# A change to a kernel

A Trainium2 kernel in raw Bass. Each change is traced through the code before it is run; then its result is given, and at the end why.

## The inputs

From the reference program:

~~~python
D_MODEL = 1024
BATCH = 1
SEQ = 2048
DEPTH = 1
SSM_WIDTH = D_MODEL // 2
SSM_GROUP = 16
SSM_GROUPS = SSM_WIDTH // SSM_GROUP
SSM_STATE = 64
SB_HEAD_DIM = 64
SB_WIDTH = D_MODEL // 2
SB_HEADS = SB_WIDTH // SB_HEAD_DIM
MIX_WIDTH = SSM_WIDTH + SB_WIDTH
IN_WIDTH = SSM_WIDTH + 3 * SB_WIDTH
Q_BLOCK = 128
MEM_LEN = 256
XA_HEADS = 4
XA_HEAD_DIM = 128
XA_WIDTH = XA_HEADS * XA_HEAD_DIM
D_FF = 4 * D_MODEL
NORM_EPS = 1e-6
DT_MIN = 1e-3
DT_MAX = 1e-1
kernel_name = "hymba_s5_stickbreaking_block"
_drawn_inputs = setup_inputs
def setup_inputs(seed: int = 0) -> dict:
    key = jax.random.key(seed)
    ks = jax.random.split(key, 32)
    def nrm(k, shape, scale):
        return jax.random.normal(k, shape, jnp.float32) * scale
    def gain(k, shape):
        return 1.0 + 0.01 * jax.random.normal(k, shape, jnp.float32)
    L = DEPTH
    n = jnp.arange(SSM_STATE, dtype=jnp.float32)
    return {
        "x": nrm(ks[0], (BATCH, SEQ, D_MODEL), 1.0),
        "mem": nrm(ks[1], (BATCH, MEM_LEN, D_MODEL), 1.0),
        "g_mix": gain(ks[2], (L, D_MODEL)),
        "w_in": nrm(ks[3], (L, D_MODEL, IN_WIDTH), D_MODEL ** -0.5),
        "ssm_a_re": -0.5 + 0.01 * jax.random.normal(ks[4], (L, SSM_GROUPS, SSM_STATE), jnp.float32),
        "ssm_a_im": jnp.pi * n + 0.01 * jax.random.normal(ks[5], (L, SSM_GROUPS, SSM_STATE), jnp.float32),
        "ssm_log_dt": jax.random.uniform(ks[6], (L, SSM_GROUPS), jnp.float32, math.log(DT_MIN), math.log(DT_MAX)),
        "ssm_b_re": nrm(ks[7], (L, SSM_GROUPS, SSM_STATE, SSM_GROUP), (2 * SSM_GROUP) ** -0.5),
        "ssm_b_im": nrm(ks[8], (L, SSM_GROUPS, SSM_STATE, SSM_GROUP), (2 * SSM_GROUP) ** -0.5),
        "ssm_c_re": nrm(ks[9], (L, SSM_GROUPS, SSM_GROUP, SSM_STATE), 0.5),
        "ssm_c_im": nrm(ks[10], (L, SSM_GROUPS, SSM_GROUP, SSM_STATE), 0.5),
        "ssm_d": nrm(ks[11], (L, SSM_WIDTH), 1.0),
        "ssm_w_glu": nrm(ks[12], (L, SSM_WIDTH, SSM_WIDTH), SSM_WIDTH ** -0.5),
        "sb_g_q": gain(ks[13], (L, SB_HEAD_DIM)),
        "sb_g_k": gain(ks[14], (L, SB_HEAD_DIM)),
        "g_out_ssm": gain(ks[15], (L, SSM_WIDTH)),
        "g_out_sb": gain(ks[16], (L, SB_WIDTH)),
        "w_out": nrm(ks[17], (L, MIX_WIDTH, D_MODEL), MIX_WIDTH ** -0.5),
        "g_xa": gain(ks[18], (L, D_MODEL)),
        "g_mem": gain(ks[19], (L, D_MODEL)),
        "xa_w_q": nrm(ks[20], (L, D_MODEL, XA_WIDTH), D_MODEL ** -0.5),
        "xa_w_kv": nrm(ks[21], (L, D_MODEL, 2 * XA_WIDTH), D_MODEL ** -0.5),
        "xa_g_q": gain(ks[22], (L, XA_HEAD_DIM)),
        "xa_g_k": gain(ks[23], (L, XA_HEAD_DIM)),
        "xa_w_o": nrm(ks[24], (L, XA_WIDTH, D_MODEL), XA_WIDTH ** -0.5),
        "g_mlp": gain(ks[25], (L, D_MODEL)),
        "w_up": nrm(ks[26], (L, D_MODEL, D_FF), D_MODEL ** -0.5),
        "w_down": nrm(ks[27], (L, D_FF, D_MODEL), D_FF ** -0.5),
    }
def setup_inputs(seed=0):
    import zlib
    import numpy as np
    out = dict(_drawn_inputs(seed))
    spreads = {}
    factors = {'g_mix': 6.438,
     'ssm_a_re': 8.0,
     'sb_g_q': 8.0,
     'sb_g_k': 8.0,
     'g_out_ssm': 8.0,
     'g_out_sb': 8.0,
     'g_xa': 8.0,
     'g_mem': 8.0,
     'xa_g_q': 8.0,
     'xa_g_k': 8.0,
     'g_mlp': 7.411}
    for name, (base, spread) in spreads.items():
        noise = np.random.default_rng([zlib.crc32(name.encode()), seed]).standard_normal(out[name].shape)
        drawn = base * np.exp(spread * noise) if base else spread * noise
        out[name] = __import__('jax').numpy.asarray(drawn.astype(out[name].dtype))
    for name, factor in factors.items():
        out[name] = (out[name] * factor).astype(out[name].dtype)
    return out
~~~

## The kernel

This version passes the check below. Parts that the changes do not touch are left out, as marked.

~~~python
import math
from contextlib import ExitStack, contextmanager
from concourse import mybir
F32 = mybir.dt.float32
F32R = mybir.dt.float32r
BF16 = mybir.dt.bfloat16
I32 = mybir.dt.int32
ALU = mybir.AluOpType
ACT = mybir.ActivationFunctionType
AX_X = mybir.AxisListType.X
P = 128
BANK = 512
# ... lines 13 to 28 left out
SUB = P // SSM_GROUP
CHUNKS = SEQ // SUB
DMA = 16
class Tally:
    def __init__(self, sem, per, lead=2):
        self.sem, self.per, self.lead = sem, per, lead
# ... lines 35 to 41 left out
    def sem(name):
        used.append(nc.alloc_semaphore(name=prefix + name))
        return used[-1]
# ... lines 45 to 49 left out
        self.eng, self.sem, self.base, self.n = eng, sem, 0, 0
# ... lines 51 to 62 left out
    for _ in range(3):
# ... lines 64 to 76 left out
        def sb(name, shape, dt=F32):
            return ctx.enter_context(nc.sbuf_tensor("p_" + name, shape, dt))
        def ps(name, shape):
            return ctx.enter_context(nc.psum_tensor("p_" + name, shape, F32))
        sem = ctx.enter_context(semaphores(nc, "p_"))
        w_hi = sb("w_hi", [P, KC, 2048], F32R)
        w_lo = sb("w_lo", [P, KC, 2048], F32R)
        ident = sb("ident", [P, P])
# ... lines 85 to 110 left out
        squared = Tally(sem("squared"), 2)
# ... lines 112 to 423 left out
    part = (n // 4 + 1) % 4
# ... lines 425 to 438 left out
def stick_breaking(nc, q_dram, k_dram, v_dram, yt_dram, ahead):
# ... lines 440 to 451 left out
    with ExitStack() as ctx:
        def sb(name, shape, dt=F32):
            return ctx.enter_context(nc.sbuf_tensor("a_" + name, shape, dt))
        sem = ctx.enter_context(semaphores(nc, "a_"))
# ... lines 456 to 460 left out
        on = [sb(f"on{b}", [P, WIDE]) for b in range(ONS)]
# ... lines 462 to 464 left out
        one = sb("one", [P, 1])
        ident = sb("ident", [P, P])
# ... lines 467 to 470 left out
        y_ps = [ctx.enter_context(nc.psum_tensor(f"a_ps_y{b}", [P, BANK], F32)) for b in range(2)]
# ... lines 472 to 481 left out
        scanned = sem("scanned")
# ... lines 483 to 487 left out
        y_copied = sem("y_copied")
        groups = [(m, t0, min(4, (s[4] - s[3]) // P - t0)) for m, s in enumerate(SLOTS)
# ... lines 490 to 503 left out
        def _(sp):
# ... lines 505 to 544 left out
        def _(pool):
# ... lines 546 to 561 left out
        def _(act):
            def sigmoids(m):
                s, a, i, k0, k1, first, last = SLOTS[m]
# ... lines 565 to 570 left out
            def copies(m):
                for g in range(first_group[m], first_group[m + 1]):
                    if by_act[g]:
                        _, t0, n = groups[g]
# ... lines 575 to 577 left out
                        act.activation(wt[m % WTS][:, t0:t0 + n, :], wt_ps[g % 2][:, 0:n * P].rearrange("p (t q) -> p t q", q=P),
                                       ACT.Copy).then_inc(copied_a, 1)
# ... lines 580 to 585 left out
        def _(dve):
# ... lines 587 to 589 left out
            dve.memset(one[:, :], 1.0).then_inc(ones_ready, 1)
# ... lines 591 to 594 left out
            def scan(m):
                s, a, i, k0, k1, first, last = SLOTS[m]
                at = SEQ - (i + 1) * P
                dve.wait_ge(sig_off, m + 1)
                if blocks_of[m] >= 2:
                    dve.wait_ge(weighed, final_slot[blocks_of[m] - 2] + 1)
                if not first:
                    dve.wait_ge(scanned, m - 1)
                dve.tensor_tensor_scan(left[a][i % 2][:, at + k0:at + k1][:, ::-1], z_ps[m % 2][:, 0:k1 - k0][:, ::-1],
                                       one[:, 0:1].to_broadcast([P, k1 - k0]),
                                       1.0 if first else left[a][i % 2][:, at + k1:at + k1 + 1],
                                       ALU.mult, ALU.bypass).then_inc(scanned, 1)
            def copies(m):
                for g in range(first_group[m], first_group[m + 1]):
                    if not by_act[g]:
                        _, t0, n = groups[g]
# ... lines 611 to 616 left out
            def copy_y(m):
                s, a, i, k0, k1, first, last = SLOTS[m]
                if last:
                    part = s * 4 + i // 4
                    dve.wait_ge(gathered, m + 1)
                    if part >= 2:
                        dve.wait_ge(y_stored[part % 2], part // 2 * 2 * DMA)
                    dve.tensor_copy(yt[a][:, part % 2, i % 4 * P:(i % 4 + 1) * P], y_ps[a][0:HEAD, 0:P]).then_inc(y_copied, 1)
# ... lines 625 to 632 left out
        def _(pe):
            pe.wait_ge(constants, 5)
            pe.wait_ge(ones_ready, 11)
            def score(m):
                s, a, i, k0, k1, first, last = SLOTS[m]
# ... lines 638 to 641 left out
                if m >= 2:
                    pe.wait_ge(scanned, m - 1)
# ... lines 644 to 659 left out
            def turn(m):
                pe.wait_ge(weighed, m + 1)
                for g in range(first_group[m], first_group[m + 1]):
                    _, t0, n = groups[g]
# ... lines 664 to 669 left out
            def gather(m):
                s, a, i, k0, k1, first, last = SLOTS[m]
                wait_copied(pe, first_group[m + 1] - 1)
                if first:
                    if i in (0, BLOCKS // 2):
                        pe.wait_ge(v_loaded[i // (BLOCKS // 2)], (s + 1) * 2 * DMA)
                    wait(pe, y_copied, 2 * (blocks_of[m] - 1) + a + 1)
# ... lines 677 to 691 left out
                if m >= GATHER_LAG:
                    gather(m - GATHER_LAG)
def ssm_scan(nc, a_re, a_im, log_dt, b_re, b_im, c_re, c_im, u_dram, y_dram):
# ... lines 695 to 701 stand in the diff
        def ps(name, shape):
            return ctx.enter_context(nc.psum_tensor("s_ps_" + name, shape, F32))
# ... lines 704 to 791 stand in the diff
                    sp.dma_start(y_dram[g * C:(g + 1) * C, :, :].rearrange("c l n -> l c n"), y[p % 2][:, i, :]
                                 ).then_inc(y_stored[p % 2], DMA)
            for b in range(2):
                sp.wait_ge(y_stored[b], PAIRS * DMA)
        @block.gpsimd
# ... lines 797 to 866 stand in the diff
            def tt(out, a, b, op):
                link(dve.tensor_tensor(out, a, b, op))
            def ts(out, a, x, op0, y_=None, op1=ALU.bypass):
# ... lines 870 to 876 stand in the diff
                ts(k, k, ROUND, ALU.subtract)
                stt(r, k, -0.693359375, ALU.mult, x, ALU.add)
                stt(r, k, 2.12194440e-4, ALU.mult, r, ALU.add)
# ... lines 880 to 882 left out
                ts(out, out, 1.0, ALU.add)
                ts(k.bitcast(I32), k, 127.0, ALU.add, 8388608.0, ALU.mult)
                tt(out, out, k, ALU.mult)
# ... lines 886 to 895 stand in the diff
            tt(num[:, 4, :], lam[:, 1, :], step, ALU.mult)
            ts(k_, num[:, 4, :], 1.0 / (2 * math.pi), ALU.mult, ROUND, ALU.add)
            ts(k_, k_, ROUND, ALU.subtract)
            stt(r_, k_, -6.28125, ALU.mult, num[:, 4, :], ALU.add)
            stt(r_, k_, -TWO_PI_MID, ALU.mult, r_, ALU.add)
            stt(r_, k_, -TWO_PI_LOW, ALU.mult, r_, ALU.add)
# ... lines 902 to 907 stand in the diff
            tt(abar[:, 0, :], e_, num[:, 9, :], ALU.mult)
            stt(abar[:, 1, :], num[:, 6, :], sgn[:, 0:1], ALU.mult, e_, ALU.mult)
# ... lines 910 to 921 left out
            tt(num[:, 13, :], num[:, 13, :], num[:, 14, :], ALU.subtract)
            tt(coef[:, 1, :], num[:, 13, :], num[:, 12, :], ALU.mult)
# ... lines 924 to 934 stand in the diff
                over = b[:, None, :, :].to_broadcast([P, n, 2, G])
                exchanged = b[:, ::-1, :][:, None, :, :].to_broadcast([P, n, 2, G])
                both(dve.tensor_tensor(straight, a, over, ALU.mult), dve.tensor_tensor(crossed, a, exchanged, ALU.mult))
                both(dve.tensor_tensor(out[:, :, 0, :], straight[:, :, 0, :], straight[:, :, 1, :], ALU.subtract),
                     dve.tensor_tensor(out[:, :, 1, :], crossed[:, :, 0, :], crossed[:, :, 1, :], ALU.add))
            m = 1
# ... lines 941 to 1065 stand in the diff
    ROWS = 512
    TILES = ROWS // P
    NF = SSM_WIDTH // P
# ... lines 1069 to 1071 left out
    def __init__(self, nc, ctx, x, u_dram, y_ssm_dram, d_skip, w_glu, g_ssm, g_sb, w_out):
        def sb(name, *shape):
            return ctx.enter_context(nc.sbuf_tensor("n_" + name, [P, *shape], F32))
# ... lines 1075 to 1085 left out
    def load_uy(self, sp, c, which, done):
        src, dst = ((self.u_dram, self.u), (self.y_ssm_dram, self.y))[which]
        for f in range(self.NF):
            sp.dma_start(dst[:, f, :].rearrange("p (l n) -> p l n", l=SUB),
                         src[f * P:(f + 1) * P, :, c * self.NCH:(c + 1) * self.NCH]).then_inc(done, DMA)
# ... lines 1091 to 1093 left out
    def load_weights(self, sp, n, done):
        if n < self.W_GLU:
            src = self.w_glu.rearrange("(k p) f -> p k f", p=P)[:, 2 * n:2 * n + 2, :]
        else:
            k = n - self.W_GLU
            src = self.w_out[k * P:(k + 1) * P, :].rearrange("p (o f) -> p o f", o=2)
        sp.dma_start(self.raw(n), src).then_inc(done, DMA)
    def load_first(self, sp, done):
        self.load_uy(sp, 0, 0, done)
        self.load_uy(sp, 0, 1, done)
        for src, dst in self.vectors:
            with self.nc.allow_non_contiguous_dma(reason="512 single values"):
                sp.dma_start(dst, src.rearrange("(k p) -> p k", p=P)).then_inc(done, DMA)
# ... lines 1107 to 1111 left out
def mix_heads(nc, first, yt_dram, x1_dram):
    ROWS, TILES, NF, RAW, W_GLU = first.ROWS, first.TILES, first.NF, first.RAW, first.W_GLU
    STEPS = SEQ // ROWS
    PRODUCTS = 2 * TILES
    with ExitStack() as ctx:
        def sb(name, shape, dt=F32):
            return ctx.enter_context(nc.sbuf_tensor("m_" + name, shape, dt))
        def ps(name, shape):
            return ctx.enter_context(nc.psum_tensor("m_ps_" + name, shape, F32))
        sem = ctx.enter_context(semaphores(nc, "m_"))
# ... lines 1122 to 1144 left out
        consts = sem("consts")
# ... lines 1146 to 1148 left out
        dve_link = sem("dve_link")
# ... lines 1150 to 1169 left out
        added = Tally(sem("added"), PRODUCTS)
# ... lines 1171 to 1176 left out
        def w_piece(n):
            if n < W_GLU:
                rows = slice(2 * n, 2 * n + 2)
# ... lines 1180 to 1184 left out
        def _(sp):
# ... lines 1186 to 1228 left out
        def _(pool):
# ... lines 1230 to 1247 left out
        def _(act):
# ... lines 1249 to 1355 left out
            def add(c, i, count=None):
                half, j = i // TILES, i % TILES
                if i == 0:
                    dve.wait_ge(normed.sem, normed.at(c, 1))
                if half == 0:
                    dve.wait_ge(x_loaded[j], count)
                else:
                    dve.wait_ge(added.sem, added.at(c, j + 1))
                dve.wait_ge(made.sem, made.at(c, i + 1))
                dve.scalar_tensor_tensor(xt[:, j, :], mix_ps[i % 2][:, :], norm[:, half, j:j + 1], xt[:, j, :],
                                         ALU.mult, ALU.add).then_inc(added.sem, 1)
# ... lines 1367 to 1442 left out
        def sb(name, shape, dt=F32):
            return ctx.enter_context(nc.sbuf_tensor("x_" + name, shape, dt))
        def ps(name, shape):
            return ctx.enter_context(nc.psum_tensor("x_ps_" + name, shape, F32))
        sem = ctx.enter_context(semaphores(nc, "x_"))
# ... lines 1448 to 1454 left out
        ident = sb("ident", [P, P])
# ... lines 1456 to 1487 left out
        consts = sem("consts")
        params_in = sem("params_in")
# ... lines 1490 to 1493 left out
        dve_link = sem("dve_link")
# ... lines 1495 to 1513 left out
        x_normed, h_low, qt_ready, q_normed, o_low, maxed, p_scaled, added = [
            tally(n) for n in ("x_normed", "h_low", "qt_ready", "q_normed", "o_low", "maxed", "p_scaled", "added")]
# ... lines 1516 to 1535 left out
        def pipeline(eng, stage, lags, before, link=None):
# ... lines 1537 to 1899 left out
        def sb(name, shape, dt=F32):
            return ctx.enter_context(nc.sbuf_tensor("f_" + name, shape, dt))
        def ps(name, shape):
            return ctx.enter_context(nc.psum_tensor("f_ps_" + name, shape, F32))
        sem = ctx.enter_context(semaphores(nc, "f_"))
# ... lines 1905 to 1918 left out
        ident = sb("ident", [P, P])
# ... lines 1920 to 1923 left out
        consts = sem("consts")
        g_in = sem("g_in")
        dve_link = sem("dve_link")
# ... lines 1927 to 1945 left out
        added = Tally(sem("added"), TILES)
# ... lines 1947 to 2092 left out
            def add(b, t, first, chunk):
                dve.wait_ge(down_made.sem, down_made.at(b, t + 1))
                dve.wait_ge(added.sem, added.at(b - 1, t + 1))
                dve.wait_ge(y_loaded[t], (chunk + 1) * DMA)
                dve.tensor_tensor(y[:, t, :], down_ps[t % 2][:, :], y[:, t, :], ALU.add).then_inc(added.sem, 1)
# ... lines 2098 to 2226 left out
        first = MixInputs(nc, ctx, t["x"], u, y_ssm, t["ssm_d"], t["ssm_w_glu"], t["g_out_ssm"], t["g_out_sb"], t["w_out"])
# ... lines 2228 to 2249 left out
~~~

## The check

Each version is built for the chip and then run in the instruction-level simulator with its race detector on. The run must end, and the outputs must be finite and agree with the reference within bounds. A version can fail by a data race, a semaphore race, a deadlock, NaN or inf, wrong values, a read of memory that it has not written, or a refusal by the build. The simulator fills memory that was never written with NaN and refuses most reads of bytes that still belong to an earlier tile.

## Change 1, to the kernel above

~~~diff
--- before.py
+++ after.py
@@ -695,7 +695,10 @@
     PC = SSM_STATE
     G = SSM_GROUPS
     C = SSM_GROUP
-    LEVELS = int(math.log2(CHUNKS))
+    PAIRS = G // 2
+    LO = 64
+    ROUND = 12582912.0
+    US, TS, VS, SS, RS = 3, 3, 3, 3, 3
     with ExitStack() as ctx:
         def sb(name, shape, dt=F32):
             return ctx.enter_context(nc.sbuf_tensor("s_" + name, shape, dt))
@@ -704,88 +707,105 @@
         sem = ctx.enter_context(semaphores(nc, "s_"))
         ident = sb("ident", [P, P])
         swap = sb("swap", [P, P])
+        sgn = sb("sgn", [P, 1])
         a_rows = sb("a_rows", [G, 2, 2, PC])
         lam = sb("lam", [P, 2, G])
         dt = sb("dt", [P, G])
         num = sb("num", [P, 16, G])
-        sgn = sb("sgn", [P, 1])
         abar = sb("abar", [P, 2, G])
         coef = sb("coef", [P, 2, G])
         pw = sb("pw", [P, SUB + 1, 2, G])
-        dbl = sb("dbl", [P, LEVELS, 2, G])
+        rho = sb("rho", [P, G])
+        turn8 = sb("turn8", [P, 2, G])
+        turn64 = sb("turn64", [P, 2, G])
+        turn128 = sb("turn128", [P, 2, G])
+        unit = sb("unit", [P, 4, G])
         b_in = sb("b_in", [P, 2, G, C])
         bb = sb("bb", [P, 2, G, C])
         c_rows = sb("c_rows", [P, 4, 3, PC])
         cc = sb("cc", [P, 2, G * C])
-        t_in = sb("t_in", [P, G, SUB, C])
+        scratch = sb("scratch", [P, 2, G * C])
+        cross = scratch[:, 0, :].rearrange("p (n a g) -> p n a g", a=2, g=G)
+        wide = sb("wide", [P, G * P])
+        kern = wide[0:C, :].rearrange("p (g s) -> p g s", g=G)
+        low = sb("low", [P, 2, G, LO])
+        mat_in = sb("mat_in", [P, G, P])
+        mat_in_j = sb("mat_in_j", [P, G, P])
         mat_out = sb("mat_out", [P, G, SUB + 1, C])
-        mat_in = sb("mat_in", [P, G, P])
-        kern = sb("kern", [C, G, P])
+        mat_out_j = sb("mat_out_j", [P, G, SUB * C])
+        t_in = mat_out_j[:, :, :].rearrange("p g (l c) -> p g l c", c=C)
         mat_within = sb("mat_within", [P, G, P])
-        scratch = sb("scratch", [P, G, C])
-        pool_scratch = [sb(f"pool_scratch{i}", [P, G, C]) for i in range(2)]
-        cross = scratch[:, :, :].rearrange("p g c -> p (g c)").rearrange("p (n a g) -> p n a g", a=2, g=G)
-        scratch2 = sb("scratch2", [P, G, C])
-        u = sb("u", [P, G, CHUNKS])
-        a_mat = [sb(f"a_mat{b}", [P, 2, LEVELS, P]) for b in range(4)]
-        turned_part = sb("turned_part", [P, LEVELS, P])
-        plain_part = [sb(f"plain_part{b}", [P, LEVELS, P]) for b in range(2)]
-        s = [sb(f"s{b}", [P, 2, CHUNKS]) for b in range(4)]
-        y = [sb(f"y{b}", [P, 2, CHUNKS]) for b in range(2)]
-        bank = [ps(f"bank{i}", [P, BANK]) for i in range(8)]
+        u = sb("u", [P, US, 8, CHUNKS])
+        table = [sb(f"table{i}", [P, 2, 2, CHUNKS]) for i in range(TS)]
+        part = sb("part", [P, 2, 2, CHUNKS // 2])
+        tilted = [sb(f"tilted{i}", [P, 2, CHUNKS]) for i in range(2)]
+        sigma = [sb(f"sigma{i}", [P, 2, CHUNKS]) for i in range(SS)]
+        s_cos = [sb(f"s_cos{i}", [P, 2, CHUNKS]) for i in range(RS)]
+        s_sin = [sb(f"s_sin{i}", [P, 2, CHUNKS]) for i in range(RS)]
+        y = [sb(f"y{i}", [P, 2, CHUNKS]) for i in range(2)]
+        v_ps = [ps(f"v{i}", [P, BANK]) for i in range(VS)]
+        j_ps = [ps(f"j{i}", [P, BANK]) for i in range(2)]
+        y_ps = [ps(f"y{i}", [P, BANK]) for i in range(2)]
+        o_ps = ps("o", [P, BANK])
         consts = sem("consts")
         params_in = sem("params_in")
         u_in = sem("u_in")
         dve_link = sem("dve_link")
         params_turned = sem("params_turned")
-        params_read = sem("params_read")
         angles = sem("angles")
         sines = sem("sines")
-        powers = sem("powers")
         in_rows = sem("in_rows")
         out_rows = sem("out_rows")
-        out_rows_p = sem("out_rows_p")
         in_turned = sem("in_turned")
         in_copied = sem("in_copied")
         kern_made = sem("kern_made")
         kern_copied = sem("kern_copied")
+        crossed_made = sem("crossed_made")
+        crossed_copied = sem("crossed_copied")
+        low_ready = sem("low_ready")
         cleared = sem("cleared")
         within_in = sem("within_in")
-        PAIRS = G // 2
-        plain_ready = sem("plain_ready")
-        turned_ready = sem("turned_ready")
-        a_ready = sem("a_ready")
+        part_ready = sem("part_ready")
+        low_copied = sem("low_copied")
+        grown = sem("grown")
         v_made = sem("v_made")
-        term_made = [sem(f"term_made{i}") for i in range(2)]
-        s_ready = [sem(f"s_ready{i}") for i in range(2)]
+        tilted_j = sem("tilted_j")
+        tilted_v = sem("tilted_v")
+        added = sem("added")
+        scanned = sem("scanned")
+        rotated = sem("rotated")
         y_made = sem("y_made")
         y_copied = sem("y_copied")
         y_stored = [sem(f"y_stored{i}") for i in range(2)]
-        STEP = LEVELS + 1
-        POOL_POWERS = range(SUB // 2 + 1, SUB + 1)
         block = ctx.enter_context(nc.Block())
         @block.sync
         def _(sp):
-            for part, src in ((0, a_re), (1, a_im)):
+            for part_, src in ((0, a_re), (1, a_im)):
                 for copy in range(2):
-                    sp.dma_start(a_rows[:, part, copy, :], src).then_inc(params_in, DMA)
+                    sp.dma_start(a_rows[:, part_, copy, :], src).then_inc(params_in, DMA)
             sp.dma_start(dt[:, :], log_dt.partition_broadcast(P)).then_inc(params_in, DMA)
             for h, parts in ((0, (b_re, b_im)), (1, (b_im, b_re))):
                 for x in range(2):
                     sp.dma_start(b_in[h * PC:(h + 1) * PC, x, :, :], parts[x].rearrange("g p c -> p g c")
                                  ).then_inc(params_in, DMA)
-            for part, src in enumerate((c_re, c_im, c_re)):
-                sp.dma_start(c_rows[:, :, part, :], src.rearrange("(s g) c p -> (g c) s p", s=4)).then_inc(params_in, DMA)
-            for slab in range(4):
+            for part_, src in enumerate((c_re, c_im, c_re)):
+                sp.dma_start(c_rows[:, :, part_, :], src.rearrange("(s g) c p -> (g c) s p", s=4)).then_inc(params_in, DMA)
+            def load_u(slab):
+                if slab >= US:
+                    sp.wait_ge(y_made, 4 * (slab - US + 1))
                 for l in range(SUB):
-                    sp.dma_start(u[l * C:(l + 1) * C, slab * 8:(slab + 1) * 8, :],
+                    sp.dma_start(u[l * C:(l + 1) * C, slab % US, :, :],
                                  u_dram[slab * P:(slab + 1) * P, l, :].rearrange("(g c) n -> c g n", c=C)
                                  ).then_inc(u_in, DMA)
+            for slab in range(US):
+                load_u(slab)
             sp.wait_ge(kern_copied, G // 4)
             sp.wait_ge(cleared, 1)
             for l in range(SUB):
                 sp.dma_start(mat_within[l * C:(l + 1) * C, :, l * C:], kern[:, :, 0:P - l * C]).then_inc(within_in, DMA)
             for p in range(PAIRS):
+                if p == 4 * (4 - US):
+                    load_u(US)
                 sp.wait_ge(y_copied, p + 1)
                 for i in range(2):
                     g = 2 * p + i
@@ -797,70 +817,103 @@
         def _(pool):
             fill_identity(pool, ident[:, :], consts)
             pool.wait_ge(consts, 2)
-            pool.tensor_copy(swap[:, 0:PC], ident[:, PC:P]).then_inc(consts, 1)
-            pool.tensor_copy(swap[:, PC:P], ident[:, 0:PC]).then_inc(consts, 1)
             pool.memset(sgn[:, :], 1.0).then_inc(consts, 1)
-            pool.wait_ge(consts, 5)
+            pool.wait_ge(consts, 3)
             pool.memset(sgn[0:PC, :], -1.0).then_inc(consts, 1)
+            pool.wait_ge(consts, 4)
+            for x, other in ((0, 1), (1, 0)):
+                pool.tensor_tensor(swap[:, x * PC:(x + 1) * PC], ident[:, other * PC:(other + 1) * PC],
+                                   sgn[:, 0:1].to_broadcast([P, PC]), ALU.mult).then_inc(consts, 1)
+            for i in range(RS):
+                pool.memset(s_cos[i][:, :, 0:1], 0.0).then_inc(consts, 1)
+                pool.memset(s_sin[i][:, :, 0:1], 0.0).then_inc(consts, 1)
             pool.memset(mat_within[:, :, :], 0.0).then_inc(cleared, 1)
-            pool.wait_ge(powers, 1)
-            pool.wait_ge(consts, 6)
-            def make_out_rows():
-                c_of = [cc[:, x, :].rearrange("p (g c) -> p g c", c=C) for x in range(2)]
-                for n, m in enumerate(POOL_POWERS):
-                    if n:
-                        pool.wait_ge(out_rows_p, 3 * n)
-                    for x in range(2):
-                        pool.tensor_tensor(pool_scratch[x][:, :, :], c_of[x], pw[:, m, x, :, None].to_broadcast([P, G, C]),
-                                           ALU.mult).then_inc(out_rows_p, 1)
-                    pool.wait_ge(out_rows_p, 3 * n + 2)
-                    pool.tensor_tensor(mat_out[:, :, m, :], pool_scratch[0][:, :, :], pool_scratch[1][:, :, :], ALU.add
-                                       ).then_inc(out_rows_p, 1)
-            make_out_rows()
-            for g in range(G):
-                if g >= 1:
-                    pool.wait_ge(a_ready, g)
-                pool.tensor_tensor(turned_part[:, :, :], swap[:, None, :].to_broadcast([P, LEVELS, P]),
-                                   dbl[:, :, 1, g:g + 1].to_broadcast([P, LEVELS, P]), ALU.mult
-                                   ).then_inc(turned_ready, 1)
-                pool.wait_ge(turned_ready, g + 1)
-                pool.wait_ge(plain_ready, g + 1)
-                if g >= 8:
-                    pool.wait_ge(y_made, g // 2 - 3)
-                pool.tensor_tensor(a_mat[g // 2 % 4][:, g % 2, :, :], plain_part[g % 2][:, :, :], turned_part[:, :, :],
-                                   ALU.add).then_inc(a_ready, 1)
+            pool.wait_ge(consts, 6 + 2 * RS)
+            pool.wait_ge(low_ready, 1)
+            def grow(p):
+                t = table[p % TS]
+                pool.wait_ge(low_copied, p + 1)
+                if p >= TS:
+                    pool.wait_ge(rotated, 2 * (p - TS + 1))
+                    pool.wait_ge(added, p - TS + 1)
+                for level, (m, turn) in enumerate(((LO, turn64), (2 * LO, turn128))):
+                    for i in range(2):
+                        g = 2 * p + i
+                        if level:
+                            pool.wait_ge(grown, 8 * p + 2 * i + 2)
+                        pool.wait_ge(part_ready, 4 * p + 2 * level + i + 1)
+                        c = turn[:, 0, g:g + 1]
+                        pool.scalar_tensor_tensor(t[:, 0, i, m:2 * m], t[:, 0, i, 0:m], c, part[:, i, 1, 0:m],
+                                                  ALU.mult, ALU.subtract).then_inc(grown, 1)
+                        pool.scalar_tensor_tensor(t[:, 1, i, m:2 * m], t[:, 1, i, 0:m], c, part[:, i, 0, 0:m],
+                                                  ALU.mult, ALU.add).then_inc(grown, 1)
+            def rotate(p):
+                pool.wait_ge(scanned, 2 * p + 2)
+                if p >= RS:
+                    pool.wait_ge(y_made, p - RS + 1)
+                t, now = table[p % TS], sigma[p % SS][:, :, 0:CHUNKS - 1]
+                pool.tensor_tensor(s_cos[p % RS][:, :, 1:CHUNKS], t[:, 0, :, 0:CHUNKS - 1], now, ALU.mult
+                                   ).then_inc(rotated, 1)
+                pool.tensor_tensor(s_sin[p % RS][:, :, 1:CHUNKS], t[:, 1, :, 0:CHUNKS - 1], now, ALU.mult
+                                   ).then_inc(rotated, 1)
+            grow(0)
+            grow(1)
+            for p in range(PAIRS):
+                rotate(p)
+                if p + 2 < PAIRS:
+                    grow(p + 2)
         @block.scalar
         def _(act):
             act.wait_ge(angles, 1)
             act.activation(num[:, 6, :], num[:, 5, :], ACT.Sin).then_inc(sines, 1)
             act.activation(num[:, 7, :], num[:, 5, :], ACT.Sin, scale=0.5).then_inc(sines, 1)
-            act.wait_ge(powers, 1)
-            act.wait_ge(consts, 2)
-            def plain(g):
-                if g >= 2:
-                    act.wait_ge(a_ready, g - 1)
-                for k in range(LEVELS):
-                    ins = act.activation(plain_part[g % 2][:, k, :], ident[:, :], ACT.Copy, scale=dbl[:, k, 0, g:g + 1])
-                ins.then_inc(plain_ready, 1)
-            plain(0)
-            plain(1)
-            for n in range(G // 4):
+            def copy_in(n):
                 act.wait_ge(in_turned, n + 1)
-                act.activation(mat_in[:, 4 * n:4 * n + 4, :], bank[4 + n % 2][:, :].rearrange("p (g s) -> p g s", g=4),
-                               ACT.Copy).then_inc(in_copied, 1)
-            plain(2)
-            plain(3)
-            plain(4)
-            plain(5)
-            for p in range(PAIRS):
-                if 2 * p + 7 < G:
-                    plain(2 * p + 6)
-                    plain(2 * p + 7)
+                groups = slice(4 * n, 4 * n + 4)
+                bank = j_ps[n % 2][:, :].rearrange("p (g s) -> p g s", g=4)
+                act.activation(mat_in[:, groups, :], bank, ACT.Copy).then_inc(in_copied, 1)
+                act.activation(mat_in_j[:, groups, 0:PC], bank[:, :, PC:P], ACT.Copy).then_inc(in_copied, 1)
+                act.activation(mat_in_j[:, groups, PC:P], bank[:, :, 0:PC], ACT.Copy, scale=-1.0).then_inc(in_copied, 1)
+            def parts(p):
+                t = table[p % TS]
+                if p >= TS:
+                    act.wait_ge(rotated, 2 * (p - TS + 1))
+                    act.wait_ge(added, p - TS + 1)
+                act.activation(t[:, :, :, 0:LO], low[:, :, 2 * p:2 * p + 2, :], ACT.Copy).then_inc(low_copied, 1)
+                for level, (m, turn) in enumerate(((LO, turn64), (2 * LO, turn128))):
+                    for i in range(2):
+                        g = 2 * p + i
+                        if level:
+                            act.wait_ge(grown, 8 * p + 2 * i + 2)
+                            src = t[:, :, i, 0:m]
+                        else:
+                            if p:
+                                act.wait_ge(grown, 8 * (p - 1) + 4 + 2 * i + 2)
+                            src = low[:, :, g, :]
+                        act.activation(part[:, i, :, 0:m], src, ACT.Copy, scale=turn[:, 1, g:g + 1]).then_inc(part_ready, 1)
+            def copy_y(p):
                 act.wait_ge(y_made, p + 1)
                 if p >= 2:
                     act.wait_ge(y_stored[p % 2], p // 2 * 2 * DMA)
-                act.activation(y[p % 2][:, :, :], bank[2 + p % 2][:, :].rearrange("p (g n) -> p g n", g=2),
+                act.activation(y[p % 2][:, :, :], y_ps[p % 2][:, :].rearrange("p (g n) -> p g n", g=2),
                                ACT.Copy).then_inc(y_copied, 1)
+            for n in range(G // 4):
+                copy_in(n)
+            act.wait_ge(low_ready, 1)
+            parts(0)
+            for n in range(G // 4):
+                act.wait_ge(kern_made, n + 1)
+                act.activation(kern[:, 4 * n:4 * n + 4, :], y_ps[n % 2][0:C, :].rearrange("p (g s) -> p g s", g=4),
+                               ACT.Copy).then_inc(kern_copied, 1)
+            parts(1)
+            for n in range(G // 4):
+                act.wait_ge(crossed_made, n + 1)
+                act.activation(mat_out_j[:, 4 * n:4 * n + 4, :], o_ps[:, :].rearrange("p (g s) -> p g s", g=4),
+                               ACT.Copy).then_inc(crossed_copied, 1)
+            for p in range(PAIRS):
+                if p + 2 < PAIRS:
+                    parts(p + 2)
+                copy_y(p)
         @block.vector
         def _(dve):
             link = Chain(dve, dve_link)
@@ -870,7 +923,11 @@
                 link(dve.tensor_scalar(out, a, x, y_, op0, op1))
             def stt(out, a, x, op0, b, op1):
                 link(dve.scalar_tensor_tensor(out, a, x, b, op0, op1))
-            ROUND = 12582912.0
+            def both(*instructions):
+                for ins in instructions[:-1]:
+                    ins.then_inc(dve_link, 1)
+                    link.n += 1
+                link(instructions[-1])
             def exp_of(out, x, k, r):
                 ts(x, x, -87.0, ALU.max, 88.0, ALU.min)
                 ts(k, x, 1.4426950408889634, ALU.mult, ROUND, ALU.add)
@@ -886,10 +943,10 @@
             dve.wait_ge(params_in, 12 * DMA)
             dve.wait_ge(consts, 6)
             dve.wait_ge(params_turned, 2)
-            link(dve.tensor_copy(lam[:, :, :], bank[0][:, 0:2 * G].rearrange("p (a g) -> p a g", a=2)))
+            link(dve.tensor_copy(lam[:, :, :], v_ps[0][:, 0:2 * G].rearrange("p (a g) -> p a g", a=2)))
             dve.wait_ge(params_turned, 10)
             for x in range(2):
-                ts(cc[:, x, :], bank[1 + x][:, :], sgn[:, 0:1], ALU.mult, -1.0, ALU.mult)
+                ts(cc[:, x, :], v_ps[1 + x][:, :], sgn[:, 0:1], ALU.mult, -1.0, ALU.mult)
             step, x_, k_, r_, e_ = dt[:, :], num[:, 0, :], num[:, 1, :], num[:, 2, :], num[:, 3, :]
             exp_of(num[:, 8, :], step, k_, r_)
             step = num[:, 8, :]
@@ -902,6 +959,9 @@
             dve.tensor_scalar(num[:, 5, :], r_, -3.1415925, 3.1415925, ALU.max, ALU.min).then_inc(angles, 1)
             tt(x_, lam[:, 0, :], step, ALU.mult)
             exp_of(e_, x_, k_, r_)
+            tt(rho[:, :], e_, e_, ALU.mult)
+            tt(rho[:, :], rho[:, :], rho[:, :], ALU.mult)
+            tt(rho[:, :], rho[:, :], rho[:, :], ALU.mult)
             dve.wait_ge(sines, 2)
             tt(num[:, 9, :], num[:, 7, :], num[:, 7, :], ALU.mult)
             ts(num[:, 9, :], num[:, 9, :], -2.0, ALU.mult, 1.0, ALU.add)
@@ -924,11 +984,6 @@
             link(dve.memset(pw[:, 0, 0, :], 1.0))
             link(dve.memset(pw[:, 0, 1, :], 0.0))
             link(dve.tensor_copy(pw[:, 1, :, :], abar[:, :, :]))
-            def both(*instructions):
-                for ins in instructions[:-1]:
-                    ins.then_inc(dve_link, 1)
-                    link.n += 1
-                link(instructions[-1])
             def complex_product(out, a, b, n):
                 straight = cross[:, 0:n, :, :]
                 crossed = cross[:, n:2 * n, :, :]
@@ -941,125 +996,173 @@
             while m < SUB:
                 complex_product(pw[:, m + 1:2 * m + 1, :, :], pw[:, 1:m + 1, :, :], pw[:, m, :, :], m)
                 m *= 2
-            link(dve.tensor_copy(dbl[:, 0, 0, :], pw[:, SUB, 0, :]))
-            ts(dbl[:, 0, 1, :], pw[:, SUB, 1, :], -1.0, ALU.mult)
-            for k in range(1, LEVELS):
-                complex_product(dbl[:, k:k + 1, :, :], dbl[:, k - 1:k, :, :], dbl[:, k - 1, :, :], 1)
-            dve.engine_nop().then_inc(powers, 1)
             def by_group(x):
                 return x[:, :, None].to_broadcast([P, G, C])
             def pair_of_products(a, x, b, y_):
-                both(dve.tensor_tensor(scratch[:, :, :], a, by_group(x), ALU.mult),
-                     dve.tensor_tensor(scratch2[:, :, :], b, by_group(y_), ALU.mult))
-            pair_of_products(b_in[:, 0, :, :], coef[:, 0, :], b_in[:, 1, :, :], coef[:, 1, :])
-            tt(bb[:, 0, :, :], scratch[:, :, :], scratch2[:, :, :], ALU.add)
-            pair_of_products(b_in[:, 1, :, :], coef[:, 0, :], b_in[:, 0, :, :], coef[:, 1, :])
-            tt(bb[:, 1, :, :], scratch[:, :, :], scratch2[:, :, :], ALU.subtract)
-            for l in range(SUB):
-                pair_of_products(bb[:, 0, :, :], pw[:, SUB - 1 - l, 0, :], bb[:, 1, :, :], pw[:, SUB - 1 - l, 1, :])
-                tt(t_in[:, :, l, :], scratch[:, :, :], scratch2[:, :, :], ALU.add)
-            dve.engine_nop().then_inc(in_rows, 1)
+                s0, s1 = [scratch[:, i, :].rearrange("p (g c) -> p g c", c=C) for i in range(2)]
+                both(dve.tensor_tensor(s0, a, by_group(x), ALU.mult), dve.tensor_tensor(s1, b, by_group(y_), ALU.mult))
+                return s0, s1
+            s0, s1 = pair_of_products(b_in[:, 0, :, :], coef[:, 0, :], b_in[:, 1, :, :], coef[:, 1, :])
+            tt(bb[:, 0, :, :], s0, s1, ALU.add)
+            s0, s1 = pair_of_products(b_in[:, 1, :, :], coef[:, 0, :], b_in[:, 0, :, :], coef[:, 1, :])
+            tt(bb[:, 1, :, :], s0, s1, ALU.subtract)
+            wide4 = wide[:, :].rearrange("p (g l c) -> p g l c", g=G, c=C)
+            def by_power(powers, x):
+                return powers[:, :, x, :].rearrange("p l g -> p g l")[:, :, :, None].to_broadcast([P, G, SUB, C])
+            def by_row(rows):
+                return rows[:, :, None, :].to_broadcast([P, G, SUB, C])
+            down = pw[:, 0:SUB, :, :][:, ::-1, :, :]
+            both(dve.tensor_tensor(t_in, by_row(bb[:, 0, :, :]), by_power(down, 0), ALU.mult),
+                 dve.tensor_tensor(wide4, by_row(bb[:, 1, :, :]), by_power(down, 1), ALU.mult))
+            dve.tensor_tensor(t_in, t_in, wide4, ALU.add).then_inc(in_rows, 1)
+            def normalise(v, n, shape):
+                t = wide[:, 0:3 * n * G].rearrange("p (x g n) -> p x g n", x=3, g=G)
+                both(dve.tensor_tensor(t[:, 0, :, :], v[:, 0, :, :], v[:, 0, :, :], ALU.mult),
+                     dve.tensor_tensor(t[:, 1, :, :], v[:, 1, :, :], v[:, 1, :, :], ALU.mult))
+                tt(t[:, 2, :, :], t[:, 0, :, :], t[:, 1, :, :], ALU.add)
+                ts(t[:, 2, :, :], t[:, 2, :, :], -0.5, ALU.mult, 1.5, ALU.add)
+                both(dve.tensor_tensor(v[:, 0, :, :], v[:, 0, :, :], t[:, 2, :, :], ALU.mult),
+                     dve.tensor_tensor(v[:, 1, :, :], v[:, 1, :, :], t[:, 2, :, :], ALU.mult))
+            def squared(out, v):
+                both(dve.tensor_tensor(unit[:, 0, :], v[:, 0, :], v[:, 0, :], ALU.mult),
+                     dve.tensor_tensor(unit[:, 1, :], v[:, 1, :], v[:, 1, :], ALU.mult),
+                     dve.scalar_tensor_tensor(unit[:, 2, :], v[:, 0, :], 2.0, v[:, 1, :], ALU.mult, ALU.mult))
+                both(dve.tensor_tensor(out[:, 0, :], unit[:, 0, :], unit[:, 1, :], ALU.subtract),
+                     dve.tensor_copy(out[:, 1, :], unit[:, 2, :]))
+            def one(v):
+                return v[:, :, :, None]
+            dve.wait_ge(in_rows, 1)
+            both(dve.tensor_copy(turn8[:, 0, :], num[:, 9, :]), dve.tensor_copy(turn8[:, 1, :], num[:, 6, :]))
+            for _ in range(3):
+                squared(turn8, turn8)
+            normalise(one(turn8), 1, None)
+            link(dve.tensor_copy(low[:, :, :, 0], turn8[:, :, :]))
+            m = 1
+            while m < LO:
+                first, last = low[:, :, :, 0:m], low[:, :, :, m - 1:m]
+                straight, crossed = [wide[:, i * 2 * G * m:(i + 1) * 2 * G * m].rearrange("p (a g n) -> p a g n", a=2, g=G)
+                                     for i in range(2)]
+                both(dve.tensor_tensor(straight, first, last[:, 0:1, :, :].to_broadcast([P, 2, G, m]), ALU.mult),
+                     dve.tensor_tensor(crossed, first, last[:, 1:2, :, :].to_broadcast([P, 2, G, m]), ALU.mult))
+                both(dve.tensor_tensor(low[:, 0, :, m:2 * m], straight[:, 0, :, :], crossed[:, 1, :, :], ALU.subtract),
+                     dve.tensor_tensor(low[:, 1, :, m:2 * m], straight[:, 1, :, :], crossed[:, 0, :, :], ALU.add))
+                m *= 2
+                if m == 16:
+                    normalise(low[:, :, :, 0:m], m, None)
+            link(dve.tensor_copy(turn64[:, :, :], low[:, :, :, LO - 1]))
+            normalise(one(turn64), 1, None)
+            squared(turn128, turn64)
+            normalise(one(turn128), 1, None)
+            dve.engine_nop().then_inc(low_ready, 1)
+            dve.wait_ge(in_turned, G // 4)
             c_of = [cc[:, x, :].rearrange("p (g c) -> p g c", c=C) for x in range(2)]
-            for m in range(POOL_POWERS[0]):
-                pair_of_products(c_of[0], pw[:, m, 0, :], c_of[1], pw[:, m, 1, :])
-                tt(mat_out[:, :, m, :], scratch[:, :, :], scratch2[:, :, :], ALU.add)
-            dve.engine_nop().then_inc(out_rows, 1)
-            for n in range(G // 4):
-                dve.wait_ge(kern_made, n + 1)
-                dve.tensor_copy(kern[:, 4 * n:4 * n + 4, :], bank[6 + n % 2][0:C, :].rearrange("p (g s) -> p g s", g=4)
-                                ).then_inc(kern_copied, 1)
-            for b in range(4):
-                link(dve.memset(s[b][:, :, 0:1], 0.0))
-            def take_v(p):
+            above = pw[:, 1:SUB + 1, :, :]
+            both(dve.tensor_copy(mat_out[:, :, 0, :], c_of[0]),
+                 dve.tensor_tensor(mat_out[:, :, 1:, :], by_row(c_of[0]), by_power(above, 0), ALU.mult),
+                 dve.tensor_tensor(wide4, by_row(c_of[1]), by_power(above, 1), ALU.mult))
+            dve.tensor_tensor(mat_out[:, :, 1:, :], mat_out[:, :, 1:, :], wide4, ALU.add).then_inc(out_rows, 1)
+            def two(bank):
+                return bank[:, :].rearrange("p (g n) -> p g n", g=2)
+            def tilt(p):
+                t = table[p % TS]
                 dve.wait_ge(v_made, p + 1)
-                if p >= 4:
-                    dve.wait_ge(y_made, p - 3)
-                dve.tensor_copy(s[p % 4][:, :, 1:CHUNKS],
-                                bank[p % 2][:, :].rearrange("p (g n) -> p g n", g=2)[:, :, 0:CHUNKS - 1]
-                                ).then_inc(s_ready[p % 2], 1)
-            def add_term(p, k):
-                d = 1 << k
-                dve.wait_ge(term_made[p % 2], p // 2 * LEVELS + k + 1)
-                dve.wait_ge(s_ready[p % 2], p // 2 * STEP + k + 1)
-                dve.tensor_tensor(s[p % 4][:, :, d:], s[p % 4][:, :, d:],
-                                  bank[p % 2][:, :].rearrange("p (g n) -> p g n", g=2)[:, :, 0:CHUNKS - d],
-                                  ALU.add).then_inc(s_ready[p % 2], 1)
-            for q in range(PAIRS // 2):
-                take_v(2 * q)
-                take_v(2 * q + 1)
-                for k in range(LEVELS):
-                    add_term(2 * q, k)
-                    add_term(2 * q + 1, k)
+                dve.wait_ge(grown, 8 * p + 8)
+                if p >= 2:
+                    dve.wait_ge(added, p - 1)
+                dve.tensor_tensor(tilted[p % 2][:, :, :], two(j_ps[p % 2]), t[:, 1, :, :], ALU.mult).then_inc(tilted_j, 1)
+                dve.tensor_tensor(two(v_ps[p % VS]), two(v_ps[p % VS]), t[:, 0, :, :], ALU.mult).then_inc(tilted_v, 1)
+            def add(p):
+                dve.wait_ge(tilted_j, p + 1)
+                dve.wait_ge(tilted_v, p + 1)
+                dve.tensor_tensor(two(v_ps[p % VS]), two(v_ps[p % VS]), tilted[p % 2][:, :, :], ALU.add).then_inc(added, 1)
+            def scan(p):
+                dve.wait_ge(added, p + 1)
+                if p >= SS:
+                    dve.wait_ge(rotated, 2 * (p - SS + 1))
+                for i in range(2):
+                    g = 2 * p + i
+                    dve.tensor_tensor_scan(sigma[p % SS][:, i, :], rho[:, g:g + 1].to_broadcast([P, CHUNKS]),
+                                           v_ps[p % VS][:, i * CHUNKS:(i + 1) * CHUNKS], 0.0, ALU.mult, ALU.add
+                                           ).then_inc(scanned, 1)
+            for p in range(PAIRS + 1):
+                if p < PAIRS:
+                    tilt(p)
+                if p >= 1:
+                    scan(p - 1)
+                if p < PAIRS:
+                    add(p)
         @block.tensor
         def _(pe):
             pe.wait_ge(consts, 2)
             pe.wait_ge(params_in, 12 * DMA)
-            for part in range(2):
-                pe.transpose(bank[0][:, part * G:(part + 1) * G], a_rows[:, part, :, :].rearrange("g a p -> g (a p)"),
+            for part_ in range(2):
+                pe.transpose(v_ps[0][:, part_ * G:(part_ + 1) * G], a_rows[:, part_, :, :].rearrange("g a p -> g (a p)"),
                              ident[0:G, 0:G]).then_inc(params_turned, 1)
             for x in range(2):
                 for slab in range(4):
-                    pe.transpose(bank[1 + x][:, slab * P:(slab + 1) * P],
+                    pe.transpose(v_ps[1 + x][:, slab * P:(slab + 1) * P],
                                  c_rows[:, slab, x:x + 2, :].rearrange("q a p -> q (a p)"), ident[:, :]
                                  ).then_inc(params_turned, 1)
             pe.wait_ge(in_rows, 1)
             for n in range(G // 4):
                 if n >= 2:
-                    pe.wait_ge(in_copied, n - 1)
+                    pe.wait_ge(in_copied, 3 * (n - 1))
                 for i in range(4):
-                    mm = pe.transpose(bank[4 + n % 2][:, i * P:(i + 1) * P],
+                    mm = pe.transpose(j_ps[n % 2][:, i * P:(i + 1) * P],
                                       t_in[:, 4 * n + i, :, :].rearrange("p l c -> p (l c)"), ident[:, :])
                 mm.then_inc(in_turned, 1)
+            def make_v(p):
+                if p == 0:
+                    pe.wait_ge(in_copied, 3 * G // 4)
+                if p % 4 == 0:
+                    pe.wait_ge(u_in, (p // 4 + 1) * SUB * DMA)
+                if p >= 2:
+                    pe.wait_ge(tilted_j, p - 1)
+                if p >= VS:
+                    pe.wait_ge(scanned, 2 * (p - VS + 1))
+                for mat, bank in ((mat_in_j, j_ps[p % 2]), (mat_in, v_ps[p % VS])):
+                    for i in range(2):
+                        g = 2 * p + i
+                        mm = pe.matmul(bank[:, i * CHUNKS:(i + 1) * CHUNKS], mat[:, g, :], u[:, p // 4 % US, g % 8, :],
+                                       start=True, stop=True)
+                mm.then_inc(v_made, 1)
+            def make_y(p):
+                pe.wait_ge(rotated, 2 * p + 2)
+                if p >= 2:
+                    pe.wait_ge(y_copied, p - 1)
+                for i in range(2):
+                    g = 2 * p + i
+                    out = y_ps[p % 2][:, i * CHUNKS:(i + 1) * CHUNKS]
+                    pe.matmul(out, mat_within[:, g, :], u[:, p // 4 % US, g % 8, :], start=True, stop=False)
+                    pe.matmul(out, mat_out[:, g, 1:SUB + 1, :].rearrange("p l c -> p (l c)"), s_cos[p % RS][:, i, :],
+                              start=False, stop=False)
+                    mm = pe.matmul(out, mat_out_j[:, g, :], s_sin[p % RS][:, i, :], start=False, stop=True)
+                mm.then_inc(y_made, 1)
+            make_v(0)
+            make_v(1)
             pe.wait_ge(out_rows, 1)
-            pe.wait_ge(out_rows_p, 3 * len(POOL_POWERS))
             for n in range(G // 4):
                 if n >= 2:
                     pe.wait_ge(kern_copied, n - 1)
                 for i in range(4):
-                    mm = pe.matmul(bank[6 + n % 2][0:C, i * P:(i + 1) * P], bb[:, 0, 4 * n + i, :],
+                    mm = pe.matmul(y_ps[n % 2][0:C, i * P:(i + 1) * P], bb[:, 0, 4 * n + i, :],
                                    mat_out[:, 4 * n + i, 0:SUB, :].rearrange("p l c -> p (l c)"), start=True, stop=True)
                 mm.then_inc(kern_made, 1)
-            pe.wait_ge(in_copied, G // 4)
-            pe.wait_ge(u_in, 4 * SUB * DMA)
-            def make_v(p):
-                if p >= 2:
-                    pe.wait_ge(s_ready[p % 2], p // 2 * STEP)
-                for i in range(2):
-                    g = 2 * p + i
-                    mm = pe.matmul(bank[p % 2][:, i * CHUNKS:(i + 1) * CHUNKS], mat_in[:, g, :], u[:, g, :],
-                                   start=True, stop=True)
-                mm.then_inc(v_made, 1)
-            def make_term(p, k):
-                d = 1 << k
-                pe.wait_ge(s_ready[p % 2], p // 2 * STEP + k + 1)
-                pe.wait_ge(a_ready, 2 * p + 2)
-                for i in range(2):
-                    mm = pe.matmul(bank[p % 2][:, i * CHUNKS:(i + 1) * CHUNKS - d], a_mat[p % 4][:, i, k, :],
-                                   s[p % 4][:, i, 0:CHUNKS - d], start=True, stop=True)
-                mm.then_inc(term_made[p % 2], 1)
-            def make_y(p):
-                pe.wait_ge(s_ready[p % 2], (p // 2 + 1) * STEP)
-                if p >= 2:
-                    pe.wait_ge(y_copied, p - 1)
-                pe.wait_ge(within_in, SUB * DMA)
-                for i in range(2):
-                    g = 2 * p + i
-                    out = bank[2 + p % 2][:, i * CHUNKS:(i + 1) * CHUNKS]
-                    pe.matmul(out, mat_within[:, g, :], u[:, g, :], start=True, stop=False)
-                    mm = pe.matmul(out, mat_out[:, g, 1:SUB + 1, :].rearrange("p l c -> p (l c)"), s[p % 4][:, i, :],
-                                   start=False, stop=True)
-                mm.then_inc(y_made, 1)
-            for q in range(PAIRS // 2):
-                make_v(2 * q)
-                make_v(2 * q + 1)
-                if q >= 1:
-                    make_y(2 * q - 2)
-                    make_y(2 * q - 1)
-                for k in range(LEVELS):
-                    make_term(2 * q, k)
-                    make_term(2 * q + 1, k)
-            make_y(PAIRS - 2)
-            make_y(PAIRS - 1)
+            for n in range(G // 4):
+                if n >= 1:
+                    pe.wait_ge(crossed_copied, n)
+                mm = pe.matmul(o_ps[:, :].rearrange("p (g l c) -> p g l c", g=4, c=C), swap[:, :], mat_out[:, 4 * n:4 * n + 4, 1:SUB + 1, :],
+                               start=True, stop=True)
+                mm.then_inc(crossed_made, 1)
+            pe.wait_ge(kern_copied, G // 4)
+            pe.wait_ge(crossed_copied, G // 4)
+            for p in range(PAIRS):
+                if p == 0:
+                    make_v(2)
+                    pe.wait_ge(within_in, SUB * DMA)
+                elif p + 2 < PAIRS:
+                    make_v(p + 2)
+                make_y(p)
 TWO_PI_MID = 0.0019350051879882812
 TWO_PI_LOW = 2 * math.pi - 6.28125 - TWO_PI_MID
 class MixInputs:
~~~

### Trace

1. The hunks, in the diff's order.
   - Constants: LEVELS goes; PAIRS, LO=64, ROUND and ring depths of 3 come.
   - Buffers: `wide`, `low`, `mat_in_j`, `mat_out_j`, `table`, `part`, `tilted`, `sigma`, `s_cos` and `s_sin` are new. `u` becomes a ring of 3 slabs. `kern` and `t_in` become views. PSUM is `v_ps` x3, `j_ps` x2, `y_ps` x2, `o_ps`.
   - Semaphores: new tallies for the rotation pipeline; `u_in` stays single.
   - SP: `load_u(slab)` for 0..2, then slab 3 inside the pair loop.
   - Pool: signed `swap`, zero columns, `grow`, `rotate`.
   - ACT: `copy_in`, `parts`, kernel copies, crossed copies, `copy_y`.
   - DVE: `rho`, wide products, `normalise`, `squared`, `low`, `tilt`, `add`, `scan`.
   - PE: banks renamed; `make_v`, crossed matmuls, `make_y`.

2. Does SBUF still fit? Sizes are bytes per partition, with SUB=8 and CHUNKS=256. Everything down to `cc` in declaration order, `scratch` excluded, is 24068. `scratch` adds 4096, giving 28164. `wide`, `low`, `mat_in` and `mat_in_j` add 65536, giving 93700. `mat_out` 18432, `mat_out_j` 16384 and `mat_within` 16384 give 144900. `u` 24576 gives 169476. `table` 12288, `part` 2048 and `tilted` 4096 give 187908. `sigma`, `s_cos` and `s_sin` at 6144 each give 206340, and `y` 4096 gives 210436. The usable space is about 208 KiB, so about 2,400 remain. The old total by the same sum is 206980, so the growth is 3456. PSUM is 3+2+2+1 = 8 banks. The printed sum fits; allocations made outside this function are not all printed.

3. Do the aliases hold? `t_in` lies in `mat_out_j`. PE reads it up to `in_turned` 8. ACT passes all eight `in_turned` waits in `copy_in` before it writes `mat_out_j`. `kern` lies in `wide[0:C]`. The last DVE read of `wide` is the add carrying `out_rows`, PE waits for `out_rows` before making kernels, and ACT copies after `kern_made`. DVE also waits `in_rows` 1 before `normalise` rewrites `wide`. Growth at m=32 uses 2*2*32*32 = 4096 elements, the width of `wide`. Both aliases are ordered.

4. Are the signs of the rotation right? `mat_in_j` gives (im, -re), which is -i·v. `tilt` and `add` form v·cos + (-i·v)·sin = v·e^(-i(n+1)θ). `scan` multiplies by `rho`, which is e squared three times, the eighth power. `rotate` shifts by one column and multiplies back. `swap` puts the lower half on top and the negated top below, so `mat_out_j` applied to `s_sin` gives C·(i·s). `turn8` takes `num` 9 and 6, squared three times. Whether the omitted lines 910 to 921 touch those two rows is not visible. The printed algebra agrees.

5. Can the table pipeline deadlock? For p=0, ACT copies `low` (`low_copied` 1) and makes two parts. Pool raises `grown` to 4, with ACT's level 1 waiting for 2 and 4. `grown` reaches 8 and `tilt(0)` passes. In a middle trip, p=5, `parts(5)` waits `rotated` 6 and `added` 3, and it runs in ACT's trip 3 after `copy_y(2)`. `y_made` 3 needs `rotated` 6, so both follow. For the last, p=15, `grow(15)` follows `rotate(13)` and needs `parts(15)`, which ACT issues in its trip 13 after `copy_y(12)`. PE makes v(15) in its trip 13 before y(13). No cycle appears.

6. Are the PSUM rings safe? `make_v(3)` rewrites `v_ps[0]` after `scanned` 2, which covers both scans of pair 0, and rewrites `j_ps[1]` after `tilted_j` 2. `add` waits for `tilted_j` and `tilted_v`. `part` at p=1, i=0 is rewritten after `grown` 8*0+4+0+2 = 6, when Pool's level 1 reads of i=0 are done. `y_ps` kernel use ends at `kern_copied` 8, which PE waits for before its loop. These rings close.

7. Is `consts` counted correctly? Identity 2, sign memset 3, negative half 4, swap 6, zero columns 12. Pool waits 6 + 2*3 = 12, and DVE waits 6, which covers `sgn` and `swap`. The count agrees.

8. How are loads of `u` matched to their reader? SP runs
   `for slab in range(US): load_u(slab)`
   and for slabs 0, 1 and 2 the branch `if slab >= US` is false. So 24 DMAs go out with no wait between them, each with `.then_inc(u_in, DMA)`. The old PE waited for `u_in` at `4 * SUB * DMA` = 512, the whole total, so every load had landed. The new line is
   `pe.wait_ge(u_in, (p // 4 + 1) * SUB * DMA)`
   reached at p=0 with the value 128. The 24 loads can together bring 384, so slab 1 or 2 can supply part of those 128 while a slab 0 load is unfinished.

9. Does issue order on SP rescue it? The Trainium skill's DMA page says that completion is not FIFO per issuing engine, and that a shared semaphore with several DMAs in flight can pass its threshold before the earlier one has landed. So 128 does not identify slab 0.

10. Does another wait cover the read? PE's earlier waits are `consts`, `params_in`, `in_rows` and `in_copied`. None of their producers waits for `u_in`. The `within_in` wait comes only after v(0), v(1) and v(2), and it counts other DMAs. So v(0)'s read of `u[:, 0, ...]` rests on the ambiguous threshold alone.

11. Do later trips repeat it? At p=4 the value is 256 against 384 possible, but by then PE has passed the `within_in` wait, whose DMAs SP issued on the same queue after those 24 loads. At p=8 it is 384, behind the same `within_in` wait, and slab 3 may already be issued, since SP needs only `y_made` 4 and `y_copied` 4. At p=12 the value is 512, the full total, and that wait is sound. Slab 3's overwrite of slot 0 is guarded by `y_made` 4, which follows v(0..3) and y(0..3).

12. Weighing: arithmetic, rings, aliases and space close on the printed lines. The partial wait on `u_in` at p=0 does not. On a usual schedule the first slabs land long before PE arrives, so wrong values are unlikely, but the race detector judges order rather than luck. The same defect could be named as a data race on `u`. The wait at 128 that increments of slabs 0, 1 and 2 can all meet is the nearer description, so a semaphore race at the first `make_v` is forecast.

Verdict before the run: it fails with a semaphore race (chance of passing: 13 in 100).

### Result

The version was refused by the build.

~~~text
ValueError: I-3045: Engine Pool is invalid for TensorScalarPtr instruction. Must be DVE. A scalar_tensor_tensor runs only on the Vector engine (DVE), and the compiler refuses the program. Use nc.vector.scalar_tensor_tensor
  line 2327, in decoder_block: ssm_scan(nc, t["ssm_a_re"], t["ssm_a_im"], t["ssm_log_dt"], t["ssm_b_re"], t["ssm_b_im"],
  line 816, in ssm_scan: @block.gpsimd
  line 859, in _: grow(0)
  line 846, in grow: pool.scalar_tensor_tensor(t[:, 0, i, m:2 * m], t[:, 0, i, 0:m], c, part[:, i, 1, 0:m],
~~~

## Trying a fix

The message says that a `scalar_tensor_tensor` was issued on Pool, while this instruction runs only on the Vector engine. Change 1 added it: `grow(0)` reaches `pool.scalar_tensor_tensor(t[:, 0, i, m:2 * m], ...)`, and the sine line below is the same slip. The build stops at the first. The repair can form `t * c - part` and `t * c + part` from Pool `tensor_tensor` calls, as Pool already does for `swap`. The product goes into the new half of `t`, and a new semaphore orders the in-place subtract and add. This keeps `grown` at 8 per pair and the work on Pool. Steps 8 to 11 name a separate fault hidden behind this one: `u_in` at 128 can be met by other slabs. One semaphore per slab removes it.

~~~diff
--- before.py
+++ after.py
@@ -750,5 +750,5 @@
         consts = sem("consts")
         params_in = sem("params_in")
-        u_in = sem("u_in")
+        u_in = [sem(f"u_in{i}") for i in range(4)]
         dve_link = sem("dve_link")
         params_turned = sem("params_turned")
@@ -768,4 +768,5 @@
         part_ready = sem("part_ready")
         low_copied = sem("low_copied")
+        scaled = sem("scaled")
         grown = sem("grown")
         v_made = sem("v_made")
@@ -797,5 +798,5 @@
                     sp.dma_start(u[l * C:(l + 1) * C, slab % US, :, :],
                                  u_dram[slab * P:(slab + 1) * P, l, :].rearrange("(g c) n -> c g n", c=C)
-                                 ).then_inc(u_in, DMA)
+                                 ).then_inc(u_in[slab], DMA)
             for slab in range(US):
                 load_u(slab)
@@ -842,10 +843,12 @@
                         if level:
                             pool.wait_ge(grown, 8 * p + 2 * i + 2)
+                        c = turn[:, 0:1, g:g + 1].to_broadcast([P, 2, m])
+                        pool.tensor_tensor(t[:, :, i, m:2 * m], t[:, :, i, 0:m], c, ALU.mult).then_inc(scaled, 1)
+                        pool.wait_ge(scaled, 4 * p + 2 * level + i + 1)
                         pool.wait_ge(part_ready, 4 * p + 2 * level + i + 1)
-                        c = turn[:, 0, g:g + 1]
-                        pool.scalar_tensor_tensor(t[:, 0, i, m:2 * m], t[:, 0, i, 0:m], c, part[:, i, 1, 0:m],
-                                                  ALU.mult, ALU.subtract).then_inc(grown, 1)
-                        pool.scalar_tensor_tensor(t[:, 1, i, m:2 * m], t[:, 1, i, 0:m], c, part[:, i, 0, 0:m],
-                                                  ALU.mult, ALU.add).then_inc(grown, 1)
+                        pool.tensor_tensor(t[:, 0, i, m:2 * m], t[:, 0, i, m:2 * m], part[:, i, 1, 0:m],
+                                           ALU.subtract).then_inc(grown, 1)
+                        pool.tensor_tensor(t[:, 1, i, m:2 * m], t[:, 1, i, m:2 * m], part[:, i, 0, 0:m],
+                                           ALU.add).then_inc(grown, 1)
             def rotate(p):
                 pool.wait_ge(scanned, 2 * p + 2)
@@ -1116,5 +1119,5 @@
                     pe.wait_ge(in_copied, 3 * G // 4)
                 if p % 4 == 0:
-                    pe.wait_ge(u_in, (p // 4 + 1) * SUB * DMA)
+                    pe.wait_ge(u_in[p // 4], SUB * DMA)
                 if p >= 2:
                     pe.wait_ge(tilted_j, p - 1)
~~~

Pool now issues only `tensor_tensor` in `grow`. `scaled` rises once per level and group, four per pair, which matches its wait, and `grown` keeps its counts. No SBUF is added; four semaphores are. Each slab's `u_in` reaches 128 only when its own eight loads land. The build stopped early, so later lines were never built or run: the four-dimensional patterns, the crossed matmul and the numerical bounds could still fail. The orders traced close, which makes a pass somewhat more likely than not. Chance of passing: 66 in 100.

The patched version passed the check.

The run confirms that the build accepts `tensor_tensor` for both steps of `grow` and that outputs, space and order pass the check; the patched version was not run on a chip. The patch cures the refusal. It gives up the fused form: three Pool instructions and one more wait per level and group, against two. The `u_in` hunks were not tested alone, so no run proves that they were needed.

## Why change 1 failed

The rule comes from the message: a `scalar_tensor_tensor` belongs on the Vector engine, whatever its shapes or waits. Before the change no printed line of `ssm_scan` broke this rule: apart from `fill_identity`, whose body is left out, the printed Pool lines of `ssm_scan` used only `tensor_copy`, `memset` and `tensor_tensor`, and its printed `scalar_tensor_tensor` calls were on `dve`.

On a chip. The build refuses this version, so no program exists and nothing reaches a chip.

On a chip. The build refuses this version, so no program exists and nothing reaches a chip.

The trace in hindsight. Step 5 missed the fault. Its counts hold, but it ran `grow` for those counts alone, "Pool raises `grown` to 4", and never tested whether Pool may execute the instruction. Step 1 listed `grow` without naming the instruction, and no later step took it up. The diff itself showed a new Pool instruction kind, where the removed Pool lines had none of that kind. That contrast called for a check, although only knowledge of the builder's rule settles it.

Step 12 never weighed a refusal by the build, so its forecast of a semaphore race was wrong: the refusal comes before any run.

The second fault named, in steps 8 to 11, was never reached, and no run tested it alone. Its argument follows the Trainium skill's DMA page on several DMAs sharing one semaphore. In the patched version each slab has its own `u_in`, so the 128 that PE waits for is that slab's whole count.

To carry over. When a change puts an instruction kind on an engine whose printed code never used it, such as `scalar_tensor_tensor` on Pool, check that the engine accepts that kind before counting its semaphores.
